# Head-projection start-up on the tensor engine: order of the first unit's matmuls against the opening x transposes, with a bank selector on head_unit

A Trainium2 kernel in raw Bass, reviewed for correctness before it was run.

## The reference

~~~python
import math
import jax, jax.numpy as jnp
from jax import lax
import numpy as np
D_MODEL = 2048
BATCH = 1
SEQ = 512
DEPTH = 1
HEAD_DIM = 128
N_HEADS_TOTAL = D_MODEL // HEAD_DIM
MIX_WIDTH = N_HEADS_TOTAL * HEAD_DIM
N_HEADS_A = (3 * N_HEADS_TOTAL) // 8
N_HEADS_B = N_HEADS_TOTAL // 4
N_HEADS_C = N_HEADS_TOTAL - N_HEADS_A - N_HEADS_B
DIFF_QK_DIM = HEAD_DIM // 2
PROJ_WIDTH = 3 * MIX_WIDTH
DILATED_PATTERNS = ((128, 1), (512, 4), (2048, 16))
DILATED_BLOCK = 128
BLOCK = 128
D_FF = 4 * D_MODEL
NUM_BUCKETS = 32
MAX_DISTANCE = 2048
EPS = 1e-6
NEG_INF = -1e30
kernel_name = "hybrid_dilated_diff_stickbreaking_block"
def rmsnorm(x, g):
    xf = x.astype(jnp.float32)
    y = xf * lax.rsqrt(jnp.mean(xf * xf, axis=-1, keepdims=True) + EPS)
    return y.astype(x.dtype) * g
def t5_bucket(dist):
    n = jnp.maximum(dist, 0)
    max_exact = NUM_BUCKETS // 2
    nf = jnp.maximum(n, max_exact).astype(jnp.float32)
    large = max_exact + (jnp.log(nf / max_exact) / math.log(MAX_DISTANCE / max_exact)
                         * (NUM_BUCKETS - max_exact)).astype(jnp.int32)
    large = jnp.minimum(large, NUM_BUCKETS - 1)
    return jnp.where(n < max_exact, n, large)
def dilated_pattern(q, k, v, table, window, dil):
    B, S, H, D = q.shape
    L = S // dil
    nk = window // dil
    blk = DILATED_BLOCK
    nb = -(-L // blk)
    Lp = nb * blk
    scale = 1.0 / math.sqrt(D)
    def to_strided(t):
        t = jnp.swapaxes(t.reshape(B, L, dil, H, D), 1, 2)
        return jnp.pad(t, ((0, 0), (0, 0), (0, Lp - L), (0, 0), (0, 0)))
    def band(t):
        ts = jnp.pad(to_strided(t), ((0, 0), (0, 0), (blk, 0), (0, 0), (0, 0)))
        ts = ts.reshape(B, dil, nb + 1, blk, H, D)
        return jnp.concatenate([ts[:, :, :-1], ts[:, :, 1:]], axis=3)
    qs = to_strided(q).reshape(B, dil, nb, blk, H, D)
    kb, vb = band(k), band(v)
    i = jnp.arange(blk)[:, None]
    c = jnp.arange(2 * blk)[None, :]
    steps = i + blk - c
    bidx = jnp.arange(nb)[:, None, None]
    valid = (steps >= 0) & (steps <= nk) & (bidx * blk + c - blk >= 0)
    bias = jnp.moveaxis(table[t5_bucket(steps * dil)], -1, 0).astype(jnp.float32)
    logits = jnp.einsum('brnihd,brnchd->brnhic', qs, kb).astype(jnp.float32) * scale + bias
    logits = jnp.where(valid[:, None], logits, NEG_INF)
    lse = jax.nn.logsumexp(logits, axis=-1)
    p = jnp.exp(logits - lse[..., None])
    out = jnp.einsum('brnhic,brnchd->brnihd', p.astype(v.dtype), vb)
    def from_strided(y):
        y = jnp.swapaxes(y[:, :, :L], 1, 2)
        return y.reshape((B, S) + y.shape[3:])
    out = from_strided(out.reshape(B, dil, Lp, H, D))
    lse = from_strided(jnp.swapaxes(lse, 3, 4).reshape(B, dil, Lp, H))
    return out, lse
def dilated_attention(q, k, v, table):
    outs, lses = [], []
    for window, dil in DILATED_PATTERNS:
        o, l = dilated_pattern(q, k, v, table, window, dil)
        outs.append(o)
        lses.append(l)
    w = jax.nn.softmax(jnp.stack(lses), axis=0)
    return jnp.einsum('pbsh,pbshd->bshd', w.astype(q.dtype), jnp.stack(outs))
def diff_attention(q, k, v, table, lam, lam_init, g):
    B, S, H, _, Dq = q.shape
    nb = S // BLOCK
    scale = 1.0 / math.sqrt(Dq)
    qblocks = jnp.moveaxis(q.reshape(B, nb, BLOCK, H, 2, Dq), 1, 0)
    s_pos = jnp.arange(S)
    def one(args):
        qi, bi = args
        t = bi * BLOCK + jnp.arange(BLOCK)
        dist = t[:, None] - s_pos[None, :]
        bias = jnp.moveaxis(table[t5_bucket(dist)], -1, 0).astype(jnp.float32)
        logits = jnp.einsum('bihpd,bshpd->bphis', qi, k).astype(jnp.float32) * scale + bias
        logits = jnp.where(dist >= 0, logits, NEG_INF)
        p = jax.nn.softmax(logits, axis=-1)
        a = p[:, 0] - lam * p[:, 1]
        return jnp.einsum('bhis,bshd->bihd', a.astype(v.dtype), v)
    out = lax.map(one, (qblocks, jnp.arange(nb)))
    out = jnp.moveaxis(out, 0, 1).reshape(B, S, H, v.shape[-1])
    return rmsnorm(out, g) * (1.0 - lam_init)
def stick_breaking_attention(q, k, v):
    B, S, H, D = q.shape
    nb = S // BLOCK
    scale = 1.0 / math.sqrt(D)
    qblocks = jnp.moveaxis(q.reshape(B, nb, BLOCK, H, D), 1, 0)
    s_pos = jnp.arange(S)
    def one(args):
        qi, bi = args
        t = bi * BLOCK + jnp.arange(BLOCK)
        mask = s_pos[None, :] < t[:, None]
        z = jnp.einsum('bihd,bshd->bhis', qi, k).astype(jnp.float32) * scale
        u = jnp.where(mask, jax.nn.log_sigmoid(-z), 0.0)
        r = lax.cumsum(u, axis=3, reverse=True) - u
        a = jnp.where(mask, jnp.exp(jax.nn.log_sigmoid(z) + r), 0.0)
        return jnp.einsum('bhis,bshd->bihd', a.astype(v.dtype), v)
    out = lax.map(one, (qblocks, jnp.arange(nb)))
    return jnp.moveaxis(out, 0, 1).reshape(B, S, H, D)
def setup_inputs(seed: int = 0) -> dict:
    key = jax.random.key(seed)
    ks = jax.random.split(key, 16)
    f32 = jnp.float32
    return {
        "x": jax.random.normal(ks[0], (BATCH, SEQ, D_MODEL), f32),
        "w_in": jax.random.normal(ks[1], (DEPTH, D_MODEL, PROJ_WIDTH), f32) * D_MODEL ** -0.5,
        "w_out": jax.random.normal(ks[2], (DEPTH, MIX_WIDTH, D_MODEL), f32) * MIX_WIDTH ** -0.5,
        "g_attn": 1.0 + 0.02 * jax.random.normal(ks[3], (DEPTH, D_MODEL), f32),
        "g_mlp": 1.0 + 0.02 * jax.random.normal(ks[4], (DEPTH, D_MODEL), f32),
        "w_mlp_in": jax.random.normal(ks[5], (DEPTH, D_MODEL, D_FF), f32) * D_MODEL ** -0.5,
        "w_mlp_out": jax.random.normal(ks[6], (DEPTH, D_FF, D_MODEL), f32) * D_FF ** -0.5,
        "rel_bias_table": 0.5 * jax.random.normal(ks[7], (NUM_BUCKETS, N_HEADS_A + N_HEADS_B), f32),
        "diff_lam_q1": 0.1 * jax.random.normal(ks[8], (DEPTH, DIFF_QK_DIM), f32),
        "diff_lam_k1": 0.1 * jax.random.normal(ks[9], (DEPTH, DIFF_QK_DIM), f32),
        "diff_lam_q2": 0.1 * jax.random.normal(ks[10], (DEPTH, DIFF_QK_DIM), f32),
        "diff_lam_k2": 0.1 * jax.random.normal(ks[11], (DEPTH, DIFF_QK_DIM), f32),
        "diff_subln_g": 1.0 + 0.02 * jax.random.normal(ks[12], (DEPTH, HEAD_DIM), f32),
        "g_final": 1.0 + 0.02 * jax.random.normal(ks[13], (D_MODEL,), f32),
    }
def reference(x, w_in, w_out, g_attn, g_mlp, w_mlp_in, w_mlp_out, rel_bias_table,
              diff_lam_q1, diff_lam_k1, diff_lam_q2, diff_lam_k2, diff_subln_g, g_final):
    B, S, _ = x.shape
    table_a = rel_bias_table[:, :N_HEADS_A]
    table_b = rel_bias_table[:, N_HEADS_A:]
    split_a = 3 * N_HEADS_A * HEAD_DIM
    split_b = split_a + 3 * N_HEADS_B * HEAD_DIM
    for l in range(DEPTH):
        h = rmsnorm(x, g_attn[l])
        proj = h @ w_in[l]
        part_a, part_b, part_c = jnp.split(proj, [split_a, split_b], axis=-1)
        qa, ka, va = [t.reshape(B, S, N_HEADS_A, HEAD_DIM) for t in jnp.split(part_a, 3, axis=-1)]
        qb, kb, vb = jnp.split(part_b, 3, axis=-1)
        qb = qb.reshape(B, S, N_HEADS_B, 2, DIFF_QK_DIM)
        kb = kb.reshape(B, S, N_HEADS_B, 2, DIFF_QK_DIM)
        vb = vb.reshape(B, S, N_HEADS_B, HEAD_DIM)
        qc, kc, vc = [t.reshape(B, S, N_HEADS_C, HEAD_DIM) for t in jnp.split(part_c, 3, axis=-1)]
        lam_init = 0.8 - 0.6 * math.exp(-0.3 * l)
        lam = (jnp.exp(jnp.sum(diff_lam_q1[l].astype(jnp.float32) * diff_lam_k1[l].astype(jnp.float32)))
               - jnp.exp(jnp.sum(diff_lam_q2[l].astype(jnp.float32) * diff_lam_k2[l].astype(jnp.float32)))
               + lam_init)
        out_a = dilated_attention(qa, ka, va, table_a)
        out_b = diff_attention(qb, kb, vb, table_b, lam, lam_init, diff_subln_g[l])
        out_c = stick_breaking_attention(qc, kc, vc)
        mixed = jnp.concatenate([out_a.reshape(B, S, -1), out_b.reshape(B, S, -1),
                                 out_c.reshape(B, S, -1)], axis=-1)
        x = x + mixed @ w_out[l]
        h = rmsnorm(x, g_mlp[l])
        x = x + jnp.square(jax.nn.relu(h @ w_mlp_in[l])) @ w_mlp_out[l]
    return rmsnorm(x, g_final)
_drawn_inputs = setup_inputs
def setup_inputs(seed=0):
    import zlib
    import numpy as np
    out = dict(_drawn_inputs(seed))
    spreads = {}
    factors = {'g_attn': 3.595,
     'g_mlp': 3.411,
     'diff_lam_k1': 8.0,
     'diff_lam_q2': 8.0,
     'diff_subln_g': 8.0,
     'g_final': 2.77}
    for name, (base, spread) in spreads.items():
        noise = np.random.default_rng([zlib.crc32(name.encode()), seed]).standard_normal(out[name].shape)
        drawn = base * np.exp(spread * noise) if base else spread * noise
        out[name] = __import__('jax').numpy.asarray(drawn.astype(out[name].dtype))
    for name, factor in factors.items():
        out[name] = (out[name] * factor).astype(out[name].dtype)
    return out
~~~

## The kernel before

This version passed the check below.

Parts that the change does not touch are left out, as marked.

~~~python
import math
from contextlib import ExitStack
import concourse.bass as bass
from concourse import mybir
F32 = mybir.dt.float32
F32R = mybir.dt.float32r
ACT = mybir.ActivationFunctionType
ALU = mybir.AluOpType
AX_X = mybir.AxisListType.X
P = 128
SEQ = 512
D = 2048
FF = 8192
NT = SEQ // P
NK = D // P
HEADS_A, HEADS_B, HEADS_C = 6, 4, 6
HEADS = HEADS_A + HEADS_B + HEADS_C
GA, GB, GC = 1, 1 + HEADS_A, 1 + HEADS_A + HEADS_B
G_OUT = HEADS
G_MLP = G_OUT + D // 512
CHUNKS = 4
UNIT_W = 512
HEAD_W = 3 * P
AHEAD = 3
SPLIT_RING = 4
EPS = 1e-6
NORM_SLOTS = [[3], [4], [5], [6, 7], [8], [9], [10, 11], [12], [13], [14, 15]] + [[]] * 6
X_CHUNKS = [(0, 128), (128, 512), (512, 1024), (1024, 1536), (1536, 2048)]
G_LAST = G_MLP + 8 * CHUNKS - 1
MASKED = -1e30
NUM_BUCKETS, MAX_DISTANCE = 32, 2048
SCALE_AC = 1.0 / math.sqrt(P)
SCALE_B = 1.0 / math.sqrt(P // 2)
LAM_INIT = 0.8 - 0.6 * math.exp(0.0)
VEC = SEQ + P
OFF_Q = [0, 128, 384, 768]
OFF_K = [0, 512, 896, 1152]
PACKED = 1280
# ... lines 39 to 47 left out
VEC_STEPS = 10 + len(bucket_runs())
def build(nc, x, w_in, w_out, g_attn, g_mlp, w_up, w_down, table, lq1, lk1, lq2, lk2, g_sub, g_final, out):
    ctx = ExitStack()
    with ctx:
        def sb(name, shape, dtype=F32):
            return ctx.enter_context(nc.sbuf_tensor(name, shape, dtype))
        def sem(name):
            return ctx.enter_context(nc.semaphore(name))
# ... lines 56 to 100 left out
        def k_of(head_is_last):
            return (h_hi[:, 0, :], h_lo[:, 0, :]) if head_is_last else (m_hi[:, NK - 2, :], m_lo[:, NK - 2, :])
        def packed_blocks(t, b):
            for k in range(0, b + 1, 2):
                n = min(2, b + 1 - k)
                o = OFF_K[k] + (b - k) * P
                if n == 2:
                    step = OFF_K[k + 1] - OFF_K[k] - P
                    yield k, n, t[:, o:o + 2 * step].rearrange("p (k i) -> p k i", k=2)[:, :, 0:P]
                else:
                    yield k, n, t[:, o:o + P].rearrange("p (k i) -> p k i", k=1)
        vec = map0[0:10, P:P + VEC + NUM_BUCKETS + 1]
        g_rows = map1[0:33, 512:512 + P]
        tab_rows = map1[0:NUM_BUCKETS, 640:650]
        bank = [ctx.enter_context(nc.psum_tensor(f"bank{i}", [P, 512], F32)) for i in range(8)]
# ... lines 116 to 118 left out
        bias_rows = nc.dram_tensor("bias_rows", [10, P, VEC], F32, kind="Internal")
# ... lines 120 to 129 left out
        s_lo = sem("unit_lo_made")
        s_unit = sem("unit_multiplied")
        s_acc = sem("acc_bank_finished_but_the_last")
        s_evac = sem("acc_bank_read")
        s_xt = sem("x_transposed")
        s_hhi = sem("h_hi_made")
        s_sq = sem("square_made")
        s_hlo = sem("h_lo_made")
        s_sqsum = sem("square_added")
        s_ssq = sem("sum_of_squares_in_psum")
# ... lines 140 to 200 left out
        def raw_loaded(G, u, after_heads):
            quads = 2 * G + (u // 4) // 2 + 1
            return 16 * quads + 32 * 2 * HEADS if after_heads else 48 * quads
        def banks_done(G, b, after_heads):
            return 4 * G - HEADS + b + 1 if after_heads else 3 * G + b + 1
        def wait_bank(engine, G, b, after_heads):
            if b == (3 if after_heads else 2):
                engine.wait_ge(s_unit, 16 * G + 16)
            else:
                engine.wait_ge(s_acc, 3 * G - HEADS + b + 1 if after_heads else 2 * G + b + 1)
        block = ctx.enter_context(nc.Block())
        @block.sync
# ... lines 213 to 315 left out
        def _(pool):
# ... lines 317 to 330 left out
            def add_squares(first):
                for n in range(first, first + NK):
                    pool.wait_ge(s_sq, n + 1)
                    if n == first:
                        nc.gpsimd.tensor_copy(sq_sum[:, :], sq_pair[n % 2]).then_inc(s_sqsum, 1)
                    else:
                        pool.wait_ge(s_sqsum, n)
                        nc.gpsimd.tensor_tensor(sq_sum[:, :], sq_sum[:, :], sq_pair[n % 2], ALU.add)\
# ... lines 339 to 362 left out
        def _(act):
            def split(G, u, width, after_heads):
                if u % 4 == 0:
                    act.wait_ge(s_raw[(u // 4) % 2], raw_loaded(G, u, after_heads))
                if not (isinstance(G, int) and 16 * G + u < SPLIT_RING):
                    act.wait_ge(s_unit, 16 * G + u - SPLIT_RING + 1)
                nc.scalar.activation(w_hi[:, u % SPLIT_RING, 0:width], raw[:, u % 8, 0:width],
                                     ACT.Copy).then_inc(s_hi, 1)
# ... lines 371 to 390 left out
            act.wait_ge(s_small, 1)
            for u in range(AHEAD):
                norm_block(u, ga_col)
                split(0, u, HEAD_W, False)
# ... lines 395 to 404 left out
            for u in range(NK):
                for n in NORM_SLOTS[u]:
                    norm_block(n, ga_col)
                split(0, u + AHEAD, HEAD_W, False)
                if u == 11:
                    act.wait_ge(s_small, 2)
# ... lines 411 to 431 left out
            with act.Fori(0, HEADS_A) as h:
                for u in range(NK):
                    split(GA + h, u + AHEAD, HEAD_W, False)
                    if u == 1:
                        copy_v(h)
# ... lines 437 to 442 left out
            with act.Fori(0, HEADS_B) as h:
                for u in range(NK):
                    split(GB + h, u + AHEAD, HEAD_W, False)
                    if u == 1:
                        copy_v(HEADS_A + h)
# ... lines 448 to 490 left out
            with act.Fori(0, HEADS_C - 2) as h:
                for u in range(NK):
                    split(GC + h, u + AHEAD, HEAD_W, False)
                    attend_c(u, h)
                head_hi(GC + h)
            for h in (HEADS_C - 2, HEADS_C - 1):
                for u in range(NK):
                    late = GC + h >= G_OUT or u + AHEAD >= NK
                    split(GC + h, u + AHEAD, UNIT_W if late else HEAD_W, late)
                    attend_c(u, h)
                if h == HEADS_C - 2:
                    head_hi(GC + h, is_last=True)
            for G in range(G_OUT + 1, G_MLP + 1):
                for u in range(NK):
                    split(G, u + AHEAD, UNIT_W, True)
                    if 1 <= u <= 4:
                        norm_block(NK + 4 * (G - G_OUT - 1) + u - 1, gm_col)
# ... lines 508 to 521 left out
            def units(G, finish=None):
                for u in range(NK):
                    split(G, u + AHEAD, UNIT_W, True)
                    if finish is not None and u < 4:
                        square_block(*finish, u)
# ... lines 527 to 552 left out
            for g in range(3):
                G = G_LAST - 3 + g
                for u in range(NK):
                    if G == G_LAST - 1 and u + AHEAD >= NK:
                        split_kept(u + AHEAD - NK)
                    else:
                        split(G, u + AHEAD, UNIT_W, True)
                    if g == 0 and u < 4:
                        square_block(c, 3, u)
                    if g > 0 and 4 <= u < 8:
                        square_piece(u - 4, g - 1)
            nc.scalar.preload_act_table(ACT.Sqrt)
            for u in range(AHEAD, NK):
                split_kept(u)
                if u in (6, 8, 10, 12):
# ... lines 568 to 579 left out
        def _(dve):
# ... lines 581 to 589 left out
            def norm_block(n, g_col):
                k = n % NK
                dve.wait_ge(s_sq, n + 1)
                nc.vector.scalar_tensor_tensor(h_lo[:, k, :], att[n % 4][:, :], g_col[:, k:k + 1],
                                               h_hi[:, k, :].bitcast(F32), ALU.mult, ALU.subtract)\
                    .then_inc(s_hlo, 1)
            def norm_rstd(n):
                dve.wait_ge(s_root, n + 1)
# ... lines 598 to 610 left out
            def probs_low(head, b):
# ... lines 612 to 616 left out
                last.then_inc(s_ptl, 1)
            for u in range(AHEAD):
                norm_block(u, ga_col)
                split(0, u, HEAD_W)
# ... lines 621 to 668 left out
            for u in range(NK):
                for n in NORM_SLOTS[u]:
                    norm_block(n, ga_col)
                split(0, u + AHEAD, HEAD_W)
                if u in (10, 11, 12):
                    make_lambda(u - 10)
# ... lines 675 to 700 left out
            with dve.Fori(0, HEADS_A) as h:
                for u in range(NK):
                    split(GA + h, u + AHEAD, HEAD_W)
                    if u in (5, 6, 7, 9):
                        probs_low(h, (5, 6, 7, 9).index(u))
# ... lines 706 to 723 left out
            with dve.Fori(0, HEADS_B) as h:
                n0 = 4 * HEADS_A + 8 * h
                for u in range(NK):
                    split(GB + h, u + AHEAD, HEAD_W)
                    if u == 2:
                        v_low(HEADS_A + h)
                    if u in (3, 5, 7, 9):
                        b = (u - 3) // 2
                        c = 2 * b
                        dve.wait_ge(s_e, n0 + 2 * b + 2)
                        nc.vector.reciprocal(rec[:, c:c + 2], sums[:, c:c + 2]).then_inc(s_r, 1)
                        dve.wait_ge(s_r, 4 * (HEADS_A + h) + b + 1)
                        rows0 = map0[:, OFF_Q[b]:OFF_Q[b] + P * (b + 1)]
                        rows1 = map1[:, OFF_Q[b]:OFF_Q[b] + P * (b + 1)]
                        nc.vector.tensor_scalar(rec[:, c + 1:c + 2], rec[:, c + 1:c + 2], neg_lam, None, ALU.mult)\
                            .then_inc(s_rl, 1)
                        nc.vector.tensor_scalar(rows0, rows0, rec[:, c:c + 1], None, ALU.mult).then_inc(s_p0, 1)
                        dve.wait_ge(s_rl, 4 * h + b + 1)
                        dve.wait_ge(s_p0, 4 * h + b + 1)
                        nc.vector.scalar_tensor_tensor(rows0, rows1, rec[:, c + 1:c + 2], rows0, ALU.mult, ALU.add)\
                            .then_inc(s_p, 1)
                    if u in (1, 3, 5, 7):
                        b = u // 2
                        pair = [logits(s_bS, 8 * h + 2 * b + m + 1, s_bL, HEADS_A + h, 0, b, m, att[m], SCALE_B)
                                for m in range(2)]
                        for m, (rows, c) in enumerate(pair):
                            row_max(s_bL, 8 * h + 2 * b + m + 1, rows, c, n0 + 2 * b + m + 1, SCALE_B)
                    if u in (6, 8, 10, 11):
                        probs_low(HEADS_A + h, (6, 8, 10, 11).index(u))
                    if u == 13:
                        dve.wait_ge(s_broot, h + 1)
                        nc.vector.scalar_tensor_tensor(b_out, b_out, gs_col, b_sq, ALU.mult, ALU.mult)\
                            .then_inc(s_bn, 1)
                        dve.wait_ge(s_bn, h + 1)
                        mixed(HEADS_A + h, b_out, HEADS_A + h + 1)
                read_head(GB + h)
            def attend_c(u, h, head):
                if u == 2:
                    v_low(head)
                for s in {11: (0,), 12: (1, 2)}.get(u, ()):
                    lo, n = C_SPAN[s]
                    dve.wait_ge(s_cah, 3 * h + s + 1)
                    nc.vector.tensor_tensor(u_lo[:, lo:lo + n], map1[:, lo:lo + n],
                                            u_hi[:, lo:lo + n].bitcast(F32), ALU.subtract).then_inc(s_cal, 1)
                if u in (3, 5, 7):
                    s = (u - 3) // 2
                    lo, n = C_SPAN[s]
                    dve.wait_ge(s_zl, 9 * h + 3 * s + 3)
                    dve.wait_ge(s_zc, 3 * h + s + 1)
                    nc.vector.scalar_tensor_tensor(map1[:, lo:lo + n], map0[:, lo:lo + n], 0.0, map1[:, lo:lo + n],
                                                   ALU.max, ALU.add).then_inc(s_sp, 1)
                if u in (4, 6, 8):
                    s = (u - 4) // 2
                    lo, n = C_SPAN[s]
                    dve.wait_ge(s_spm, 4 * h + C_BLOCKS_DONE[s])
                    nc.vector.tensor_scalar(u_hi[:, lo:lo + n], map1[:, lo:lo + n], 1.0, None, ALU.mult)\
                        .then_inc(s_uh, 1)
                    dve.wait_ge(s_uh, 3 * h + s + 1)
                    nc.vector.tensor_tensor(u_lo[:, lo:lo + n], map1[:, lo:lo + n],
                                            u_hi[:, lo:lo + n].bitcast(F32), ALU.subtract).then_inc(s_ul, 1)
                if u in (7, 9, 11):
                    s = (u - 7) // 2
                    lo, n = C_SPAN[s]
                    dve.wait_ge(s_rs, 3 * h + s + 1)
                    nc.vector.tensor_tensor(map0[:, lo:lo + n], map0[:, lo:lo + n], att[C_BANK[s]][:, 0:n],
                                            ALU.subtract).then_inc(s_d, 1)
                if u == 14:
                    dve.wait_ge(s_o, head + 1)
                    mixed(head, att[3][:, :], head + 1)
            with dve.Fori(0, HEADS_C - 2) as h:
                for u in range(NK):
                    split(GC + h, u + AHEAD, HEAD_W)
                    attend_c(u, h, HEADS_A + HEADS_B + h)
                read_head(GC + h)
            for h in (HEADS_C - 2, HEADS_C - 1):
                for u in range(NK):
                    late = GC + h >= G_OUT or u + AHEAD >= NK
                    split(GC + h, u + AHEAD, UNIT_W if late else HEAD_W)
                    attend_c(u, h, HEADS_A + HEADS_B + h)
                if h == HEADS_C - 2:
                    read_head(GC + h, is_last=True)
            def add_residual(G, g):
                for t in range(NT):
                    r = res[:, t, bass.ds(512 * g, 512)]
                    wait_bank(dve, G, t, True)
                    nc.vector.tensor_tensor(r, r, acc[t][:, :], ALU.add).then_inc(s_evac, 1)
            dve.wait_ge(s_res, 16)
            add_residual(G_OUT, 0)
            for G in range(G_OUT + 1, G_MLP + 1):
                for u in range(NK):
                    split(G, u + AHEAD, UNIT_W)
                    if 1 <= u <= 4:
                        norm_block(NK + 4 * (G - G_OUT - 1) + u - 1, gm_col)
                    if G == G_MLP and u == 9:
                        norm_rstd(1)
                if G < G_MLP:
                    add_residual(G, G - G_OUT)
            dve.wait_ge(s_rstd, 2)
            def up_tail(c, g):
                for b in range(4):
                    dve.wait_ge(s_evac, banks_done(G_MLP + 8 * c + g, b, True))
                    nc.vector.tensor_tensor(relu_s[:, b, :], relu_s[:, b, :], rstd[:, :], ALU.mult)\
                        .then_inc(s_rsc, 1)
            def hidden_block(c, g, b):
                first = 16 * c + 4 * g
                hi = m_hi[:, bass.ds(4 * g + b, 1), :].rearrange("p o c -> p (o c)")
                lo = m_lo[:, bass.ds(4 * g + b, 1), :].rearrange("p o c -> p (o c)")
                dve.wait_ge(s_rsc, first + b + 1)
                nc.vector.tensor_tensor(hi, relu_s[:, b, :], relu_s[:, b, :], ALU.mult).then_inc(s_uhh, 1)
                dve.wait_ge(s_uhh, first + b + 1)
                dve.wait_ge(s_rsq, first + b + 1)
                nc.vector.tensor_tensor(lo, late_sq[b % 2], hi.bitcast(F32), ALU.subtract)\
                    .then_inc(s_hid, 1)
            def units(G, finish=None):
                for u in range(NK):
                    split(G, u + AHEAD, UNIT_W)
                    if finish is not None and u < 4:
                        hidden_block(*finish, u)
            up_tail(0, 0)
            with dve.Fori(1, 4) as g:
                units(G_MLP + g, (0, g - 1))
                up_tail(0, g)
            units(G_MLP + 4, (0, 3))
            add_residual(G_MLP + 4, 0)
            with dve.Fori(1, 4) as g:
                units(G_MLP + 4 + g)
                add_residual(G_MLP + 4 + g, g)
            def chunk_up(c):
                units(G_MLP + 8 * c)
                up_tail(c, 0)
                with dve.Fori(1, 4) as g:
                    units(G_MLP + 8 * c + g, (c, g - 1))
                    up_tail(c, g)
            with dve.Fori(1, CHUNKS - 1) as c:
                chunk_up(c)
                units(G_MLP + 8 * c + 4, (c, 3))
                add_residual(G_MLP + 8 * c + 4, 0)
                with dve.Fori(1, 4) as g:
                    units(G_MLP + 8 * c + 4 + g)
                    add_residual(G_MLP + 8 * c + 4 + g, g)
            c = CHUNKS - 1
            chunk_up(c)
            def times_g(t, g):
                r = res[:, t, 512 * g:512 * g + 512]
                dve.wait_ge(s_fsq, 4 * g + t + 1)
                nc.vector.tensor_tensor(r, r, g_fin[:, 512 * g:512 * g + 512], ALU.mult).then_inc(s_fg, 1)
            for g in range(3):
                G = G_LAST - 3 + g
                for u in range(NK):
                    if G == G_LAST - 1 and u + AHEAD >= NK:
                        split_kept(u + AHEAD - NK)
                    else:
                        split(G, u + AHEAD, UNIT_W)
                    if g == 0 and u < 4:
                        hidden_block(c, 3, u)
                    if g > 0 and u == 8:
                        dve.wait_ge(s_gfin, 16)
                    if g > 0 and 8 <= u < 12:
                        times_g(u - 8, g - 1)
                add_residual(G, g)
            for u in range(AHEAD, NK):
                split_kept(u)
            for t in range(NT):
                times_g(t, 2)
            for t in range(NT):
                dve.wait_ge(s_acc, 3 * G_LAST - HEADS + t + 1)
                r = res[:, t, D - 512:D]
                nc.vector.tensor_tensor(r, r, acc[t][:, :], ALU.add).then_inc(s_evac, 1)
                dve.wait_ge(s_fsq, 12 + t + 1)
                nc.vector.reduce_sum(mx[:, t:t + 1], parts[:, 4 * t:4 * t + 4], AX_X).then_inc(s_ftot, 1)
                dve.wait_ge(s_froot, t + 1)
                nc.vector.reciprocal(nm[:, 4 + t:5 + t], nm[:, t:t + 1]).then_inc(s_frec, 1)
                dve.wait_ge(s_frec, t + 1)
                nc.vector.scalar_tensor_tensor(r, r, nm[:, 4 + t:5 + t], g_fin[:, D - 512:D], ALU.mult, ALU.mult)\
                    .then_inc(s_finb, 1)
        @block.tensor
        def _(pe):
            def mm(o, a, b, start, stop=True):
                return nc.tensor.matmul(o, a, b, start=start, stop=stop, skip_group_check=True)
            def mm3(o, a_hi, a_lo, b_hi, b_lo, start):
                mm(o, a_hi, b_hi, start=start)
                mm(o, a_hi, b_lo, start=False)
                return mm(o, a_lo, b_hi, start=False)
            def head_unit(G, u):
                s = u % SPLIT_RING
                pe.wait_ge(s_lo, 16 * G + u + 1)
                for b in range(3):
                    cols = slice(b * P, b * P + P)
                    if u == 0 and not (isinstance(G, int) and G == 0):
                        pe.wait_ge(s_evac, banks_done(G - 1, b, False))
                    mm(acc[b][:, :], w_hi[:, s, cols], h_hi[:, u, :], start=(u == 0))
                    mm(acc[b][:, :], w_hi[:, s, cols], h_lo[:, u, :], start=False)
                    last = mm(acc[b][:, :], w_lo[:, s, cols], h_hi[:, u, :], start=False)
                    if u == NK - 1 and b < 2:
                        last.then_inc(s_acc, 1)
                last.then_inc(s_unit, 1)
            def by_token_unit(G, u, prev_after_heads=True):
                s = u % SPLIT_RING
                pe.wait_ge(s_lo, 16 * G + u + 1)
                for t in range(NT):
                    toks = slice(t * P, t * P + P)
                    if u == 0:
                        if prev_after_heads:
                            pe.wait_ge(s_evac, banks_done(G - 1, t, True))
                        elif t < 3:
                            pe.wait_ge(s_evac, banks_done(G - 1, t, False))
                    mm(acc[t][:, :], m_hi[:, u, toks], w_hi[:, s, :], start=(u == 0))
                    mm(acc[t][:, :], m_hi[:, u, toks], w_lo[:, s, :], start=False)
                    last = mm(acc[t][:, :], m_lo[:, u, toks], w_hi[:, s, :], start=False)
                    if u == NK - 1 and t < 3:
                        last.then_inc(s_acc, 1)
                last.then_inc(s_unit, 1)
            def up_unit(G, u):
                s = u % SPLIT_RING
                pe.wait_ge(s_lo, 16 * G + u + 1)
                for b in range(4):
                    cols = slice(b * P, b * P + P)
                    if u == 0:
                        pe.wait_ge(s_evac, banks_done(G - 1, b, True))
                    mm(acc[b][:, :], w_hi[:, s, cols], h_hi[:, u, :], start=(u == 0))
                    mm(acc[b][:, :], w_hi[:, s, cols], h_lo[:, u, :], start=False)
                    last = mm(acc[b][:, :], w_lo[:, s, cols], h_hi[:, u, :], start=False)
                    if u == NK - 1 and b < 3:
                        last.then_inc(s_acc, 1)
                last.then_inc(s_unit, 1)
            def transpose_x(n):
                k = n % NK
                if n < NK and k in (0, 1, 4, 8, 12):
                    pe.wait_ge(s_x[(0, 1, 4, 8, 12).index(k)], 16)
                if n >= NK:
                    G = G_OUT + (n - NK) // 4
                    pe.wait_ge(s_evac, banks_done(G, 3, True))
                if n >= 4:
                    pe.wait_ge(s_hlo, n - 3)
                if n == 3:
                    pe.wait_ge(s_small, 2)
                for t in range(NT):
                    last = nc.tensor.transpose(att[n % 4][:, t * P:t * P + P], res[:, t, k * P:k * P + P],
                                               ident[:, :])
                last.then_inc(s_xt, 1)
            def sum_squares(n):
                pe.wait_ge(s_sqsum, NK * (n + 1))
                pe.wait_ge(s_hlo, NK * (n + 1))
                mm(att[3][:, :], ones[:, :], sq_sum[:, :], start=True).then_inc(s_ssq, 1)
            pe.wait_ge(s_const, 4)
            pe.wait_ge(s_garow, 16)
            nc.tensor.transpose(att[3][:, 0:16], g_rows[0:16, :], ident[0:16, 0:16]).then_inc(s_colT, 1)
            for n in range(AHEAD):
                transpose_x(n)
            pe.wait_ge(s_rowsl, 48)
            pe.wait_ge(s_small, 1)
            nc.tensor.transpose(att[3][:, 0:33], g_rows, ident[0:33, 0:33])
            nc.tensor.transpose(att[3][0:10, 64:64 + NUM_BUCKETS], tab_rows,
                                ident[0:NUM_BUCKETS, 0:NUM_BUCKETS]).then_inc(s_colT, 1)
            for u in range(NK):
                pe.wait_ge(s_hlo, u + 1)
                head_unit(0, u)
                for n in NORM_SLOTS[u]:
                    transpose_x(n)
                if u == 11:
                    sum_squares(0)
            def transpose_v(head):
                pe.wait_ge(s_evac, 3 * head + 3)
                for b in range(NT):
                    last = nc.tensor.transpose(att[3][:, b * P:b * P + P], v_t[:, b * P:b * P + P], ident[:, :])
                last.then_inc(s_vt, 1)
            def transpose_probs(head, b):
                pe.wait_ge(s_p, 4 * head + b + 1)
                if b >= 2:
                    pe.wait_ge(s_ptl, 4 * head + b - 1)
                for k in range(b + 1):
                    last = nc.tensor.transpose(tr_bank[b % 2][:, k * P:k * P + P],
                                               map0[:, OFF_Q[b] + k * P:OFF_Q[b] + k * P + P], ident[:, :])
                last.then_inc(s_pt, 1)
            def head_out(head):
                pe.wait_ge(s_vl, head + 1)
                for b in range(NT):
                    v, r = slice(b * P, b * P + P), slice(OFF_K[b], OFF_K[b] + SEQ - b * P)
                    last = mm3(att[3][:, b * P:SEQ], v_hi[:, v], v_lo[:, v], u_hi[:, r], u_lo[:, r], b == 0)
                last.then_inc(s_o, 1)
            k_hi, k_lo = k_of(False)
            with pe.Fori(0, HEADS_A) as h:
                for u in range(NK):
                    head_unit(GA + h, u)
                    if u == 0:
                        transpose_v(h)
                    if u <= 3:
                        if u >= 2:
                            pe.wait_ge(s_aL, 4 * h + u - 1)
                        rows, keys = slice(u * P, u * P + P), slice(0, P * (u + 1))
                        if u == 0:
                            pe.wait_ge(s_qkl, 2 * h + 2)
                        mm3(att[u % 2][:, keys], q_hi[:, rows], q_lo[:, rows], k_hi[:, keys], k_lo[:, keys],
                            True).then_inc(s_aS, 1)
                    if u in (4, 5, 6, 8):
                        transpose_probs(h, (4, 5, 6, 8).index(u))
                    if u == 10:
                        pe.wait_ge(s_ptl, 4 * h + 4)
                        head_out(h)
            with pe.Fori(0, HEADS_B) as h:
                for u in range(NK):
                    head_unit(GB + h, u)
                    if u == 0:
                        transpose_v(HEADS_A + h)
                    if u in (0, 2, 4, 6):
                        b = u // 2
                        for m in range(2):
                            if b >= 1:
                                pe.wait_ge(s_bL, 8 * h + 2 * b + m - 1)
                            half = slice(m * (P // 2), (m + 1) * (P // 2))
                            rows, keys = slice(b * P, b * P + P), slice(0, P * (b + 1))
                            if b == 0 and m == 0:
                                pe.wait_ge(s_qkl, 2 * (HEADS_A + h) + 2)
                            mm3(att[m][:, keys], q_hi[half, rows], q_lo[half, rows], k_hi[half, keys],
                                k_lo[half, keys], True).then_inc(s_bS, 1)
                    if u in (4, 6, 8, 10):
                        transpose_probs(HEADS_A + h, (u - 4) // 2)
                    if u == 11:
                        pe.wait_ge(s_ptl, 4 * (HEADS_A + h) + 4)
                        head_out(HEADS_A + h)
                    if u == 12:
                        pe.wait_ge(s_bo, 2 * h + 1)
                        mm(att[0][:, :], ones[:, :], b_sq, start=True).then_inc(s_bssq, 1)
            def attend_c(u, h, head):
                if u == 0:
                    transpose_v(head)
                    k_hi, k_lo = k_of(isinstance(h, int))
                    pe.wait_ge(s_qkl, 2 * head + 2)
                    for s, blocks in enumerate(C_ITEMS):
                        for j, b in enumerate(blocks):
                            o = OFF_K[b] - C_SPAN[s][0]
                            keys, rows = slice(b * P, b * P + P), slice(b * P, SEQ)
                            last = mm3(att[C_BANK[s]][:, o:o + SEQ - b * P], k_hi[:, keys], k_lo[:, keys],
                                       q_hi[:, rows], q_lo[:, rows], j == 0)
                        last.then_inc(s_z, 1)
                if u in (6, 8, 10):
                    s = (u - 6) // 2
                    pe.wait_ge(s_ul, 3 * h + s + 1)
                    first = True
                    for b in C_ITEMS[s]:
                        o = OFF_K[b] - C_SPAN[s][0]
                        for later in range(b, NT):
                            weight = tri_r if later == b else ones_r
                            skip = (later - b) * P
                            for part in (u_hi, u_lo):
                                last = mm(att[C_BANK[s]][:, o + skip:o + SEQ - b * P], weight[:, :],
                                          part[:, OFF_K[later]:OFF_K[later] + SEQ - later * P], start=first)
                                first = False
                    last.then_inc(s_rs, 1)
                if u == 13:
                    pe.wait_ge(s_cal, 3 * h + 3)
                    head_out(head)
            pe.wait_ge(s_tri, 1)
            with pe.Fori(0, HEADS_C - 1) as h:
                for u in range(NK):
                    head_unit(GC + h, u)
                    attend_c(u, h, HEADS_A + HEADS_B + h)
            for u in range(NK):
                if u == NK - 1:
                    pe.wait_ge(s_mix, HEADS)
                by_token_unit(G_OUT, u, prev_after_heads=False)
                attend_c(u, HEADS_C - 1, HEADS - 1)
            for G in range(G_OUT + 1, G_MLP):
                for u in range(NK):
                    by_token_unit(G, u)
                    if u < 4:
                        transpose_x(NK + 4 * (G - G_OUT - 1) + u)
            for u in range(NK):
                if u >= NK - 4:
                    pe.wait_ge(s_hlo, NK + u + 1)
                if u == 0:
                    pe.wait_ge(s_hlo, 2 * NK - 4)
                up_unit(G_MLP, u)
                if u < 4:
                    transpose_x(2 * NK - 4 + u)
                if u == 7:
                    sum_squares(1)
            with pe.Fori(1, 4) as g:
                for u in range(NK):
                    up_unit(G_MLP + g, u)
            def down(c, g):
                for u in range(NK):
                    if u % 4 == 0:
                        pe.wait_ge(s_hid, NK * c + u + 4)
                    by_token_unit(G_MLP + 8 * c + 4 + g, u)
            with pe.Fori(0, 4) as g:
                down(0, g)
            def up(c):
                with pe.Fori(0, 4) as g:
                    for u in range(NK):
                        up_unit(G_MLP + 8 * c + g, u)
            with pe.Fori(1, CHUNKS - 1) as c:
                up(c)
                with pe.Fori(0, 4) as g:
                    down(c, g)
            up(CHUNKS - 1)
            with pe.Fori(0, 3) as g:
                down(CHUNKS - 1, g)
            for tiles in ((0, 1), (2,), (3,)):
                for u in range(NK):
                    if tiles[0] == 0:
                        pe.wait_ge(s_lo, 16 * G_LAST + u + 1)
                    for t in tiles:
                        toks = slice(t * P, t * P + P)
                        if u == 0:
                            pe.wait_ge(s_evac, banks_done(G_LAST - 1, t, True))
                        mm(acc[t][:, :], m_hi[:, u, toks], h_hi[:, u, :], start=(u == 0))
                        mm(acc[t][:, :], m_hi[:, u, toks], h_lo[:, u, :], start=False)
                        last = mm(acc[t][:, :], m_lo[:, u, toks], h_hi[:, u, :], start=False)
                        if u == NK - 1:
                            last.then_inc(s_acc, 1)
C_ITEMS = ((2, 3), (1,), (0,))
C_SPAN = ((OFF_K[2], 384), (OFF_K[1], 384), (OFF_K[0], 512))
C_BANK = (2, 1, 0)
C_BLOCKS_DONE = (2, 3, 4)
def b_lam(rows, i):
    return rows[:, 64 * i:64 * i + 64]
_INS = ["x", "w_in", "w_out", "g_attn", "g_mlp", "w_mlp_in", "w_mlp_out", "rel_bias_table",
        "diff_lam_q1", "diff_lam_k1", "diff_lam_q2", "diff_lam_k2", "diff_subln_g", "g_final"]
def kernel(**inputs):
    import numpy as np
    import concourse.bacc as bacc
    from concourse.bass_utils import run_bass_kernel_spmd
    nc = bacc.Bacc("TRN2", target_bir_lowering=False, num_devices=1,
                   dynamic_dma_scratch_size=1024)
    arrays, args = {}, []
    for name in _INS:
        a = np.ascontiguousarray(inputs[name])
        arrays[f"in_{name}"] = a
        args.append(nc.dram_tensor(f"in_{name}", a.shape, mybir.dt.from_np(a.dtype), kind="ExternalInput").ap())
    args.append(nc.dram_tensor("out_0", (1, SEQ, D), F32, kind="ExternalOutput").ap())
    build(nc, *args)
# ... lines 1156 to 1158 left out
~~~

## The change

The tensor engine should start real matmul work as soon as the first normalised block and the first split weight unit exist, instead of first doing every opening transpose. `head_unit` gains a `banks` argument so that unit 0 of group 0 can be issued in two parts. Banks 0 and 1 go right after `transpose_x(0)`, and bank 2 goes at the old place in the loop. The unit's completion is still signalled once, by the part that contains bank 2.

~~~diff
--- before.py
+++ after.py
@@ -903,21 +903,22 @@
             def mm3(o, a_hi, a_lo, b_hi, b_lo, start):
                 mm(o, a_hi, b_hi, start=start)
                 mm(o, a_hi, b_lo, start=False)
                 return mm(o, a_lo, b_hi, start=False)
-            def head_unit(G, u):
+            def head_unit(G, u, banks=(0, 1, 2)):
                 s = u % SPLIT_RING
                 pe.wait_ge(s_lo, 16 * G + u + 1)
-                for b in range(3):
+                for b in banks:
                     cols = slice(b * P, b * P + P)
                     if u == 0 and not (isinstance(G, int) and G == 0):
                         pe.wait_ge(s_evac, banks_done(G - 1, b, False))
                     mm(acc[b][:, :], w_hi[:, s, cols], h_hi[:, u, :], start=(u == 0))
                     mm(acc[b][:, :], w_hi[:, s, cols], h_lo[:, u, :], start=False)
                     last = mm(acc[b][:, :], w_lo[:, s, cols], h_hi[:, u, :], start=False)
                     if u == NK - 1 and b < 2:
                         last.then_inc(s_acc, 1)
-                last.then_inc(s_unit, 1)
+                if 2 in banks:
+                    last.then_inc(s_unit, 1)
             def by_token_unit(G, u, prev_after_heads=True):
                 s = u % SPLIT_RING
                 pe.wait_ge(s_lo, 16 * G + u + 1)
                 for t in range(NT):
@@ -967,18 +968,21 @@
                 mm(att[3][:, :], ones[:, :], sq_sum[:, :], start=True).then_inc(s_ssq, 1)
             pe.wait_ge(s_const, 4)
             pe.wait_ge(s_garow, 16)
             nc.tensor.transpose(att[3][:, 0:16], g_rows[0:16, :], ident[0:16, 0:16]).then_inc(s_colT, 1)
-            for n in range(AHEAD):
+            transpose_x(0)
+            pe.wait_ge(s_hlo, 1)
+            head_unit(0, 0, banks=(0, 1))
+            for n in range(1, AHEAD):
                 transpose_x(n)
             pe.wait_ge(s_rowsl, 48)
             pe.wait_ge(s_small, 1)
             nc.tensor.transpose(att[3][:, 0:33], g_rows, ident[0:33, 0:33])
             nc.tensor.transpose(att[3][0:10, 64:64 + NUM_BUCKETS], tab_rows,
                                 ident[0:NUM_BUCKETS, 0:NUM_BUCKETS]).then_inc(s_colT, 1)
             for u in range(NK):
                 pe.wait_ge(s_hlo, u + 1)
-                head_unit(0, u)
+                head_unit(0, u, banks=(2,) if u == 0 else (0, 1, 2))
                 for n in NORM_SLOTS[u]:
                     transpose_x(n)
                 if u == 11:
                     sum_squares(0)
~~~

## The check

The check is the build for the chip, then a run in the instruction-level simulator with its race detector on. The run must end, and the outputs must be finite and agree with the reference within bounds. The ways it can end:

A. it passes
B. a data race: two accesses to the same memory (SBUF, PSUM or DRAM) that nothing orders, a PSUM bank conflict among them
C. a semaphore race: a wait that different increments can meet, or an increment or clear that is not ordered with a wait and can change what the wait sees
D. deadlock or hang: instructions wait on each other for ever, whether the build finds the cycle, the simulator stops, or the run times out
E. NaN or inf turns up in an output or on the way
F. wrong values: finite, but they differ from the reference by more than the check allows
G. a read of memory that was never written or still holds another tile's data, or an access out of bounds
H. the build refuses the kernel: no space, an operand or instruction that the hardware rules do not allow, or a check of the builder such as low-precision accumulation
I. the chip stops the program with an error

## The review, before the run

Only the tensor engine's program changes, and only before and in trip `u == 0` of the group-0 loop. The risks are a wait cycle, a wrong semaphore count, or a lost ordering for what the early matmuls touch.

**Wait cycle.** The tensor engine now blocks on `pe.wait_ge(s_hlo, 1)` and, inside `head_unit`, on `s_lo >= 1` before it issues `transpose_x(1)`.
- `s_hlo = 1` comes from the vector engine's `norm_block(0)`, which needs `s_sq >= 1` from the scalar engine.
- The scalar engine waits for `s_small >= 1`, then runs `norm_block(0, ga_col)` and `split(0, 0, ...)` before `norm_block(1)`. Its block 0 needs `transpose_x(0)`, which has been issued. `s_small = 1` depends on the first `s_colT`, also issued earlier.
- `s_lo = 1` comes from the vector engine's `split(0, 0)`, which directly follows its `norm_block(0)`. It needs the scalar engine's `split(0, 0)`, which waits only for the first quad of raw weights. For units 0 to 3 the ring wait is skipped by `16 * G + u < SPLIT_RING`.
- Both loops alternate norm and split per `u`, so nothing for block 0 sits behind block 1 or 2. `s_colT = 2` is not needed in that prefix either: the two loops show no wait on it.

The scalar engine's `norm_block` body is left out. A wait there on a later `s_xt` would close a cycle. The one transpose per block and the matching `s_sq`/`s_hlo` numbering make `n + 1` the natural count. This is the place that deserves the least trust.

**Counts.** With `banks=(0, 1)` at `u = 0`, the guard `if 2 in banks` suppresses `s_unit`, and `u == NK - 1` is false, so `s_acc` is untouched. The `(2,)` call gives the single `s_unit` increment. Group 0 therefore still yields 16 on `s_unit` and 2 on `s_acc`. All other callers use the default, which contains 2. The repeated waits for `s_hlo` 1 and `s_lo` 1 are already satisfied on the second call.

**Weight ring.** Slot 0 of `w_hi`/`w_lo` is now read in two instalments. Its next writer is unit 4, which waits for `s_unit >= 1`. That fires after bank 2's last matmul, which is after the bank 0 and 1 matmuls in tensor order. Slot 0 cannot be refilled between the halves.

**Operands.** `h_hi[:, 0, :]` and `h_lo[:, 0, :]` are covered by the same `s_hlo >= 1` as before, and the split weights by `s_lo >= 1`. The old path also had `s_rowsl` and `s_small` behind it. `s_rowsl` concerns only rows in `map1`, which these matmuls do not touch, and `s_small >= 1` still follows through the scalar engine's own wait.

**PSUM.** `acc[0]` and `acc[1]` stay open while transposes write `att[1]`, `att[2]` and `att[3]`. The PSUM page says that a starting matmul clears written bits only in its own 2 KiB bank, and these are separate bank tensors. The old loop already interleaved `transpose_x(3)` and later blocks with open accumulators. Bank 2's start flag is issued once, since `start=(u == 0)` runs per bank in exactly one of the two calls. No bank is started twice and none is skipped. For group 0 no `s_evac` wait is needed.

**att reuse.** `att[3]` is overwritten by the second constant transpose, still after `pe.wait_ge(s_small, 1)`. `transpose_x(3)` still waits for `s_small` 2, and blocks from 4 on for `s_hlo`. The first three blocks use distinct banks 0, 1 and 2.

**Numerics and build.** Each bank sees the same matmuls in the same order, with no new shape or dtype. `last` is bound in both partial calls.

Chances: A 0.95, B 0.01, C 0.005, D 0.02, E 0.002, F 0.006, G 0.003, H 0.003, I 0.001.

Forecast: A.

## The result

The version passed the check.

## Which parts matter

Each of these was run through the same check:

- the change without its part at lines 919 to 919 (from `last.then_inc(s_unit, 1)`) of the kernel before: failed with a data race ("RaceCondition: Single-core race (core 0) / WRITE(w_hi) without proper synchronization with prior op READ(w_hi) which is DVE instruction #62, but this WRITE is only synchronized with DVE instructions through #60. / Prior Instruction I-2982 : DVE TensorTensor wait:S[unit_hi_made]>=11 out=[dt.float32r@w_lo_set+1024:[[2048, 128], [1, 384]]] in=[dt.float32@raw_set+1024:[[4096, 128], [1, 384]], dt.float32@w_hi_set+1024:[[2048, 128], [1, 384]]] op=AluOpType.subtract  update:S[unit_lo_made]++1")

## Why

The version passed, so the moved matmuls, the partial call and the new wait before `transpose_x(1)` are all sound under this check. One run with a part left out shows which line carries the count.

**Count of `s_unit`.** `head_unit` now runs twice for unit 0 of group 0, with banks `(0, 1)` and then `(2,)`. The guard `if 2 in banks:` lets only the second call execute `last.then_inc(s_unit, 1)`. Group 0 therefore adds 16 and unit n is signalled by value n + 1, as the ring wait `act.wait_ge(s_unit, 16 * G + u - SPLIT_RING + 1)` assumes.

**What the guard prevents.** With the increment unconditional, `s_unit` runs one ahead from then on, and the run failed with a race on `w_hi`.
- The reported reader waits for `unit_hi_made>=11` and reads `w_hi_set+1024`. That is unit 10: slot 10 % 4 = 2, and 2 × 512 = 1024.
- Slot 2 is next written by the scalar engine's split of unit 14, which waits for `s_unit >= 14 - 4 + 1 = 11`.
- With the extra increment, 11 is reached when unit 9 has been multiplied. Unit 9's matmuls waited for `s_hlo >= 10` and `s_lo >= 10`. Both counts are reached before the vector engine's subtraction for unit 10, so that subtraction is not covered.

This agrees with the message that the write is "only synchronized with DVE instructions through #60".

**Why unit 14 and not unit 4.** The likely reason is in `NORM_SLOTS`. Trips 0 to 9 each list at least one block, and the tensor engine transposes those blocks after `head_unit` of that trip. If the scalar engine's `norm_block`, which is left out, waits for that transpose, its splits in those trips are ordered by `s_xt` as well. Trip 10 splits unit 13 over unit 9's slot, still covered by trip 9's transposes. Trip 11 splits unit 14 and has only `s_unit`. The message fits this, but the `norm_block` body is not printed.

**Ring slot 0 between the halves.** Bank 2 of unit 0 still reads `w_hi` slot 0 after the three opening transposes. Its next writer, unit 4, waits for `s_unit >= 1`, which now means that bank 2's last matmul is done.

**The new wait.** In tensor-engine order, `transpose_x(0)` comes first, then `pe.wait_ge(s_hlo, 1)` and the `s_lo >= 1` wait, then `transpose_x(1)`. The tensor engine waits for the vector engine's `norm_block(0, ga_col)` and `split(0, 0, HEAD_W)`, which stand ahead of block 1 in its loop. The scalar engine has the same order. Placing the partial call before `transpose_x(0)` would put the tensor engine behind a block that needs its own later transpose, and should hang (not run).

**Banks.** Across the two calls each of the three banks gets `start=(u == 0)` once. `acc[0]` and `acc[1]` stay open while the transposes write `att` banks, and the Trainium skill's PSUM page limits a starting matmul's clearing to its own 2 KiB bank. Listing a bank in both calls would not necessarily show as a wrong value, since the second start recomputes it, but it would waste work (not run).

**Not settled.** No run shows that the early start saves time. No run isolates the `s_hlo` wait or the place of the call.

## On a chip

The simulator pass shows no time gained and does not exercise a chip's real engine timing; no chip run is shown. The PSUM page says that two engines in one bank and quadrant at once raise an error on the chip; the early matmuls write `acc` banks, and the vector engine's `norm_block` reads `att` banks. That these are different banks is taken from the eight `bank` tensors and the names; the lines that define `acc` and `att` are left out.

## The review in hindsight

The forecast was right, and two steps decided it. One was the count: "The `(2,)` call gives the single `s_unit` increment." The run without the guard confirms that this count carries the design. The other was following the scalar and vector loops to see that block 0 and unit 0 come ahead of block 1, so the tensor engine's new wait can be met.

Its stated doubt was a wait in the scalar engine's left-out `norm_block` on a later `s_xt`. The pass closes it.

The ring paragraph was right, but it could have gone further. It followed slot 0 alone, to "Slot 0 cannot be refilled between the halves." Without the guard the extra count would persist: every later ring wait would be one unit early, and the reported race came at unit 10's slot, not slot 0. Working the wait out for a later unit would have shown that the guard protects the whole ring, not just the split unit.

## What to carry to other kernels

When one piece of work that the waits count as one increment is split into two calls, make sure its completion is signalled once, by the part that finishes last. An extra increment on a counting semaphore that is not cleared does not stay local: later waits on the running count can be met one step early, and the race can appear many trips on, where no other wait happens to cover it. When a wait is moved ahead of work that feeds other engines, follow each producer's program order to see that what is awaited precedes anything needing the delayed work.
